# A change to a kernel

A Trainium2 kernel in raw Bass. Each change is traced through the code before it is run; then its result is given, and at the end why.

## The inputs

From the reference program:

~~~python
D_MODEL = 1024
BATCH = 1
SEQ = 512
DEPTH = 2
N_A_LAYERS = DEPTH // 2
N_B_LAYERS = DEPTH - N_A_LAYERS
SSM_EXPAND = 2
D_INNER = SSM_EXPAND * D_MODEL
SSM_HEAD_DIM = 64
SSM_HEADS = D_INNER // SSM_HEAD_DIM
SSM_GROUPS = 4
SSM_STATE = 128
CONV_WIDTH = 4
CHUNK = 256
CONV_DIM = D_INNER + 2 * SSM_GROUPS * SSM_STATE
SSM_IN_DIM = D_INNER + CONV_DIM + SSM_HEADS
MLA_HEADS = 16
QK_NOPE = 64
QK_ROPE = 32
V_HEAD = 64
Q_LORA = 384
KV_LORA = 256
ROPE_BASE = 10000.0
Q_BLOCK = 128
MLA_IN_DIM = Q_LORA + MLA_HEADS * V_HEAD
EPS = 1e-6
DEPTH_2 = 1
CHUNK_2 = 128
A_WIDTH = D_MODEL
A_HEADS = 8
A_HEAD_DIM = A_WIDTH // A_HEADS
B_WIDTH = D_MODEL
B_GROUPS = 16
B_GROUP_DIM = B_WIDTH // B_GROUPS
CONV_WIDTH_2 = 3
D_FF = ((8 * D_MODEL // 3 + 127) // 128) * 128
N_IN = 2 * A_WIDTH + 3 * B_WIDTH + 2 * D_MODEL
_drawn_inputs = setup_inputs
def setup_inputs(seed=0):
    out = dict(first_inputs(seed))
    for name, value in second_inputs(seed + 1).items():
        if name != "x":
            out[name + "_2"] = value
    return out
def setup_inputs(seed=0):
    import zlib
    import numpy as np
    out = dict(_drawn_inputs(seed))
    spreads = {}
    factors = {'g_pre': 3.906,
     'ssm_conv_b': 4.161,
     'ssm_g_out': 6.064,
     'kv_g_in': 8.0,
     'kv_g_latent': 8.0,
     'mla_g_q': 8.0,
     'g_final': 82.313,
     'sgu_norm_2': 100.375,
     'sgu_b_2': 92.041,
     'ffn2_norm_2': 20.116,
     'ssm_D': 2.926,
     'ffn1_norm_2': 8.0,
     'mix_norm_2': 3.879,
     'conv_w_2': 3.138,
     'w_proj_b_2': 3.172}
    for name, (base, spread) in spreads.items():
        noise = np.random.default_rng([zlib.crc32(name.encode()), seed]).standard_normal(out[name].shape)
        drawn = base * np.exp(spread * noise) if base else spread * noise
        out[name] = __import__('jax').numpy.asarray(drawn.astype(out[name].dtype))
    for name, factor in factors.items():
        out[name] = (out[name] * factor).astype(out[name].dtype)
    return out
~~~

## The kernel

This version passes the check below. Parts that the changes do not touch are left out, as marked.

~~~python
from collections import defaultdict
from contextlib import ExitStack
import numpy as np
import concourse.bass as bass
from concourse import mybir
F32 = mybir.dt.float32
F32R = mybir.dt.float32r
BF16 = mybir.dt.bfloat16
I32 = mybir.dt.int32
ACT = mybir.ActivationFunctionType
ALU = mybir.AluOpType
AX = mybir.AxisListType
D = 1024
S = 512
KT = D // 128
EPS = 1e-6
FT = 22
NR = 4
# ... lines 19 to 24 stand in the diff
PI = float(np.float32(np.pi)) - 2e-7
OFF = [0, 512, 896, 1152]
# ... lines 27 to 34 left out
def vec_columns():
    at, out = 0, {}
    for name, n in VECS:
        out[name] = (at, n)
        at += n
    return out, at
# ... lines 41 to 65 stand in the diff
    seq += [("mla_in", n) for n in MLA_ORDER]
    seq += [("ukv_v", n) for n in range(2)]
# ... lines 68 to 88 left out
OUT_PARTS = {13: [(0, 0), (0, 1)], 14: [(0, 2), (0, 3), (0, 4)], 15: [(0, 5), (1, 0), (1, 1)],
             16: [(1, 2), (1, 3), (1, 4), (1, 5)], 17: [(0, 6), (1, 6)],
# ... lines 91 to 104 stand in the diff
        del gates[:]
        steps.append(("tile", n, mine, side))
        for what, m in mine:
            if what == "zgate" and m % 4 == 3:
                due.append((no + 1, ("gfold", m // 4)))
                due.append((no + 2, ("gsum", m // 4)))
# ... lines 111 to 159 stand in the diff
    tail = {0: [("gfold", 3)], 1: [x[1] for x in due] + [("gsum", 3)], 5: [("gscale", 3)]}
    return steps, gates, tail
def turn_pieces():
    rest, out = 2 * np.pi, []
    for _ in range(4):
# ... lines 165 to 173 left out
    def next(self):
        self.n += 1
        return self.h, self.n
# ... lines 177 to 180 left out
    def up(self):
        self.n += 1
        return self.h
# ... lines 184 to 187 left out
    def wait_ge(self, sem, value):
        if self.met.get(sem.name, 0) < value:
            self.met[sem.name] = value
            self.engine.wait_ge(sem, value)
class Banks:
    def __init__(self):
        self.bank, self.full, self.empty, self.before, self.top = {}, {}, {}, {}, {}
    def place(self, key, bank, full, empty):
        self.bank[key], self.full[key], self.empty[key] = bank, full, empty
        self.before[key] = self.top.get(bank)
        self.top[bank] = key
class Ring:
    def __init__(self, ids):
        self.ids, self.at = ids, 0
    def next(self):
        b = self.ids[self.at % len(self.ids)]
        self.at += 1
        return b
class Squares:
    def __init__(self):
        self.slot, self.square, self.folded, self.gone = {}, {}, {}, {}
        self.n, self.turn, self.last = 0, 0, [None, None]
    def add(self, key):
        self.n += 1
        self.square[key] = self.n
# ... lines 213 to 218 left out
    def fold(self, key):
        self.folded[key] = len(self.folded) + 1
# ... lines 221 to 223 left out
def build_in(nc, dr, out, top):
    def sem(name):
        return top.enter_context(nc.semaphore(name))
    def sb(name, shape, dt=F32, stack=top, side="right"):
        return stack.enter_context(nc.sbuf_tensor(name, shape, dt, side=side))
# ... lines 229 to 232 left out
    XR = low("XR", [128, KT, S], F32R, top)
    XL = low("XL", [128, KT, S], F32R, top)
    raw = [sb(f"raw{i}", [128, 1024]) for i in range(NR)]
    H = sb("H", [128, KT, S])
    SQ = [sb(f"SQ{i}", [128, S]) for i in range(2)]
    ACC = sb("ACC", [128, S])
    TB = sb("TB", [128, S])
    RS = sb("RS", [128, S])
    cols, nv = vec_columns()
    vec = sb("vec", [128, nv])
    ident = sb("ident", [128, 128])
# ... lines 244 to 246 left out
    SV, SS, RN, RQ, RT, RP, GV, GW, GN = [sb(n, [128, 4]) for n in ("SV", "SS", "RN", "RQ", "RT", "RP", "GV", "GW",
                                                                     "GN")]
    gain2 = sb("gain2", [128, KT])
# ... lines 250 to 256 stand in the diff
    tri = low("tri", [128, S], F32, ph2)
    pick = low("pick", [128, 32], F32R, ph2)
    before = low("before", [128, 128], F32, ph2)
    U = [low(f"U{i}", [128, S + 3], F32, ph2) for i in range(2)]
    CV = [low(f"CV{i}", [128, S], F32, ph2) for i in range(2)]
    XD = low("XD", [128, 4, 4, 128], F32, ph2)
    CB = [low(f"CB{i}", [128, 1280], F32, ph2) for i in range(2)]
    CH = low("CH", [128, S], F32R, ph2)
    HQ = low("HQ", [128, 128], F32R, ph2)
    DT, T1, T2, T3, CM = [low(n, [128, 128], F32, ph2) for n in ("DT", "T1", "T2", "T3", "CM")]
    DTT = low("DTT", [128, 4, 32], F32, ph2)
    NCT = low("NCT", [128, 4, 32], F32, ph2)
    CMT = low("CMT", [128, 4, 32], F32, ph2)
    negA = low("negA", [128, 1], F32, ph2)
    prior = low("prior", [128, 1], F32, ph2)
# ... lines 272 to 283 left out
    QT = [low(f"QT{i}", [128, S], F32, ph) for i in range(5)]
# ... lines 285 to 293 left out
    ph = ExitStack()
# ... lines 295 to 315 left out
    HLS.append(low("ffn2HL", [128, FT, S], F32R, ph))
# ... lines 317 to 328 stand in the diff
    s_res = sem("s_res")
# ... lines 330 to 340 stand in the diff
    s_zed, s_zsilu, s_zg, s_ynorm = sem("s_zed"), sem("s_zsilu"), sem("s_zg"), sem("s_ynorm")
    s_yhi, s_ylo = sem("s_yhi"), sem("s_ylo")
    s_rotarg, s_sin, s_rot = sem("s_rotarg"), sem("s_sin"), sem("s_rot")
    s_craw, s_kr, s_krope, s_ckhi, s_cklo = [sem("s_" + n) for n in ("craw", "kr", "krope", "ckhi", "cklo")]
    s_cqhi, s_cqlo = sem("s_cqhi"), sem("s_cqlo")
    s_rk, s_tq, s_sg, s_sgs, s_v, s_vt = sem("s_rk"), sem("s_tq"), sem("s_sg"), sem("s_sgs"), sem("s_v"), sem("s_vt")
    s_qp, s_qe, s_qt, s_kh = sem("s_qp"), sem("s_qe"), sem("s_qt"), sem("s_kh")
# ... lines 348 to 356 left out
    seq = unit_order()
    unit = {name: i for i, name in enumerate(seq)}
    POOL_LO = range(unit["qa", 0], unit["qb", 3] + 1)
    DVE_HI = range(unit["qa", 0], unit["mla_out", 1] + 1)
    steps, last_gates, tail = ssm_steps()
    convs = [x[1] for x in steps if x[0] == "conv"]
    conv_no = {n: i for i, n in enumerate(convs)}
# ... lines 364 to 373 left out
    def whole(name, n):
# ... lines 375 to 383 stand in the diff
            for n in {"m1": ("m1", "m2"), "m2": ()}.get(s, (s,)):
                sq.add((n, c))
            for n in {"m1": ("m1", "m2"), "m2": ()}.get(s, (s,)):
                if c:
                    sq.fold((n, c))
# ... lines 389 to 404 stand in the diff
                    bk.place("spread x", 3, (s_spread, spreads["x"] + 1), (s_rs, 1))
                elif side == "prior":
                    bk.place("prior", 3, (s_prior, 1), (s_pv, 1))
                elif side == "flip":
                    bk.place("flip", 3, (s_flip, 1), (s_nct, 1))
# ... lines 410 to 415 stand in the diff
                    s = f"g{m[0]}"
                    bk.place("sum " + s, 3, (s_sums, sums_no[s]), (s_sv, taken[s]))
# ... lines 418 to 423 stand in the diff
        elif what == "y":
# ... lines 425 to 430 left out
    ring = Ring([0, 1, 2, 4])
# ... lines 432 to 436 left out
    ring = Ring([4, 5, 6, 0, 1])
# ... lines 438 to 465 left out
    ring = Ring([7, 1, 0])
    place_project(-1)
    ring = Ring([0, 1])
# ... lines 469 to 487 left out
    ring = Ring([4, 5, 6, 1, 2])
# ... lines 489 to 491 left out
        ring = Ring([0, 1, 2, 4, 5, 6, 7] if f == 0 else [1, 2, 4, 5, 6, 7, 0])
# ... lines 493 to 524 left out
    ring, mring = Ring([5, 6, 7]), Ring([0, 1, 2, 4])
# ... lines 526 to 530 left out
    ring = Ring([0, 1, 2, 4, 5, 6, 7])
# ... lines 532 to 574 left out
    def _(e):
# ... lines 576 to 583 left out
        def opened(key):
            old = bk.before[key]
            if old is not None:
                w.wait_ge(*bk.empty[old])
            return PB[bk.bank[key]]
        def three(o, r, l, xr, xl, first, last):
            e.matmul(o, r, xr, start=first, stop=False)
            e.matmul(o, r, xl, start=False, stop=False)
            return e.matmul(o, l, xr, start=False, stop=last)
# ... lines 593 to 599 stand in the diff
            m.then_inc(s_sums, 1)
        def spread(key):
# ... lines 602 to 607 left out
        def tile_of(key, name, n, xr, xl, k=KT, ready=None, side=None):
# ... lines 609 to 616 stand in the diff
                m = three(o[:, :], r[:, c], l[:, c], xr[:, t, :], xl[:, t, :], t == 0, t == k - 1)
            m.then_inc(s_unit, 1)
        def ssm_side(what, *m):
            if what == "xsum":
                sums("x")
            elif what == "xscale":
# ... lines 623 to 628 stand in the diff
                o = opened("flip")
                w.wait_ge(s_dt, 1)
                w.wait_ge(s_cm, 1)
                e.transpose(o[:, 0:128], DT[:, :], ident[:, :])
                e.transpose(o[:, 128:256], CM[:, :], ident[:, :]).then_inc(s_flip, 1)
            elif what == "mix":
# ... lines 635 to 637 left out
                w.wait_ge(s_silu, max(conv_no[32 + g], conv_no[36 + g]) + 1)
                e.matmul(o[:, 0:n], BC[:, 0, 128 * k:128 * k + 128], BC[:, 1, 128 * k:S], start=True,
                         stop=True).then_inc(s_mix, 1)
            elif what == "tok":
                t = m[0]
                o = opened(("tok", t))
                w.wait_ge(s_silu, conv_no[16 + t] + 1)
# ... lines 645 to 650 stand in the diff
                spread(f"g{m[0]}")
        def decays(q):
            w.wait_ge(s_chh, 1)
            w.wait_ge(s_chl, 1)
            for h in (2 * q, 2 * q + 1):
# ... lines 656 to 661 stand in the diff
            w.wait_ge(s_mul, q + 1)
# ... lines 663 to 667 left out
            m.then_inc(s_y, 1)
# ... lines 669 to 676 stand in the diff
                    heads(n)
# ... lines 678 to 698 left out
        def latents():
# ... lines 700 to 710 left out
            def side(i):
                if i == 0:
                    spread("kv")
                if i == 2:
                    sums("ck")
                if i == 5:
                    spread("ck")
                if i == 8:
                    sums("cq")
# ... lines 720 to 726 stand in the diff
                    o = opened(("v", hf, i))
# ... lines 728 to 832 left out
        def ffn(f):
            name = f"ffn{f + 1}"
            def side(j):
                if f == 0 and j == 1:
                    sums("m1", 0, "m")
                    sums("m2", 4, "m")
                if f == 0 and j == READY[0]:
                    spread("both")
                if f == 0 and j == READY[0] + 2:
                    spread("first")
                if f == 1 and j == 0:
                    sums("f2")
                if f == 1 and j == READY[1]:
# ... lines 846 to 852 stand in the diff
                    r, l = take(name + "_out", 3 * c + n)
# ... lines 854 to 893 left out
        def second_mixer():
# ... lines 895 to 929 left out
            for j in range(8):
# ... lines 931 to 933 left out
                w.wait_ge(s_yblo, 8)
# ... lines 935 to 941 stand in the diff
        ffn(0)
# ... lines 943 to 946 left out
    def _(e):
# ... lines 948 to 950 left out
        def hi():
            j = n_hi[0]
            n_hi[0] += 1
            if j >= len(seq) or j in DVE_HI:
                return
            w.wait_ge(s_hi, j)
            w.wait_ge(s_raw[j % NR], 16 * (j // NR + 1))
            if j >= NS:
                w.wait_ge(s_unit, j - NS + 1)
            e.activation(wr[j % NS][:, 0:width(j)], raw[j % NR][:, 0:width(j)], ACT.Copy).then_inc(s_hi, 1)
        def square(key, src, gain=1.0):
            i = sq.slot.get(key)
            if i is None:
                e.activation(accs[key[0]][:, :], src, ACT.Square, scale=gain).then_inc(s_sq, 1)
                return
            if sq.gone[key] is not None:
                w.wait_ge(*sq_gone(sq.gone[key]))
            e.activation(SQ[i][:, :], src, ACT.Square, scale=gain).then_inc(s_sq, 1)
# ... lines 969 to 973 left out
        def gate(what, n):
            if what == "cgate":
                i = conv_no[n]
                dst = YN[:, n - 16, :] if n < 32 else BC[:, (n - 32) // 4, :]
                w.wait_ge(s_conv, i + 1)
                if n >= 32 and n % 4:
                    w.wait_ge(s_mix, 4 * (n % 4))
                e.activation(dst, CV[i % 2][:, :], ACT.Silu).then_inc(s_silu, 1)
            elif what == "zgate":
                w.wait_ge(s_zg, n + 1)
                if n % 4 == 0 and n >= 8:
                    w.wait_ge(s_sums, sums_no[f"g{n // 4 - 2}"])
                square((f"g{n // 4}", n % 4), YN[:, n, :])
        def side(what, *m):
            if what == "prior":
                w.wait_ge(s_cm, 1)
                e.activation(HQ[:, :], CM[:, :], ACT.Copy).then_inc(s_hq, 1)
                w.wait_ge(s_hq, 1)
# ... lines 992 to 1000 stand in the diff
                w.wait_ge(*bk.full["decay", h])
                w.wait_ge(s_nct, 1)
                if q >= 2:
                    w.wait_ge(s_y, q - 1)
# ... lines 1005 to 1015 left out
        def y_hi(t):
            w.wait_ge(s_ynorm, t + 1)
            e.activation(YR[:, t, :], YN[:, t, :], ACT.Copy).then_inc(s_yhi, 1)
# ... lines 1019 to 1022 left out
                x_hi(n, H[:, n, :], col(gain, n))
        def first_mixer():
# ... lines 1025 to 1050 stand in the diff
                if k == 0:
                    for x in last_gates:
# ... lines 1053 to 1173 left out
        def second_mixer():
# ... lines 1175 to 1200 left out
            for j in range(8):
# ... lines 1202 to 1208 left out
                e.activation(MG[:, 0, j, :], CW[j % 2][:, :], ACT.Copy).then_inc(s_mghi, 1)
            for n in range(8):
# ... lines 1211 to 1216 stand in the diff
        w.wait_ge(s_vec, 16)
# ... lines 1218 to 1227 stand in the diff
        attention()
        ffn(0, "mix_norm")
# ... lines 1230 to 1239 left out
    def _(e):
# ... lines 1241 to 1243 left out
        def lo():
            j = n_lo[0]
            n_lo[0] += 1
            if j >= len(seq):
                return
            if j in DVE_HI:
                w.wait_ge(s_hi, j)
                w.wait_ge(s_raw[j % NR], 16 * (j // NR + 1))
                w.wait_ge(s_unit, j - NS + 1)
                e.tensor_copy(wr[j % NS][:, 0:width(j)], raw[j % NR][:, 0:width(j)]).then_inc(s_hi, 1)
            if j in POOL_LO:
                return
            w.wait_ge(s_lo, j)
            w.wait_ge(s_hi, j + 1)
            e.tensor_tensor(wl[j % NS][:, 0:width(j)], raw[j % NR][:, 0:width(j)],
                            wr[j % NS][:, 0:width(j)].bitcast(F32), ALU.subtract).then_inc(s_lo, 1)
        def fold(*key):
            w.wait_ge(s_sq, sq.square[key])
            acc = accs[key[0]]
            if key[1] > 1:
                w.wait_ge(s_fold, sq.folded[key[0], key[1] - 1])
            i = sq.slot[key]
            e.tensor_tensor(acc[:, :], acc[:, :], SQ[i][:, :], ALU.add).then_inc(s_fold, 1)
# ... lines 1267 to 1276 left out
        def newton(dst, done, k=slice(0, 4)):
# ... lines 1278 to 1290 left out
        def root(key, n=D):
# ... lines 1292 to 1295 left out
        def row_scale(key):
            b = bk.bank["spread " + key]
            w.wait_ge(*bk.full["spread " + key])
            e.tensor_copy(RS[:, :], PB[b][:, :]).then_inc(s_rs, 1)
        def sum_of(key, n):
            w.wait_ge(*bk.full["sum " + key])
            if key != "g0":
# ... lines 1303 to 1336 stand in the diff
            if what == "xsum":
# ... lines 1338 to 1340 left out
            elif what == "prior":
                w.wait_ge(*bk.full["prior"])
                e.tensor_copy(prior[:, :], PB[3][:, 0:1]).then_inc(s_pv, 1)
                w.wait_ge(s_pv, 1)
                e.tensor_scalar(CM[:, :], CM[:, :], prior[:, 0:1], None, ALU.add).then_inc(s_cm, 1)
                w.wait_ge(s_hq, 1)
                e.tensor_tensor(T1[:, :], CM[:, :], HQ[:, :].bitcast(F32), ALU.subtract).then_inc(c.up(), 1)
                w.wait_ge(c.h, c.n)
# ... lines 1349 to 1361 stand in the diff
                w.wait_ge(*bk.full["mix", g, k])
                e.tensor_tensor(CB[g % 2][:, OFF[k]:OFF[k] + n], PB[bk.bank["mix", g, k]][:, 0:n], tri[:, 0:n],
                                ALU.mult).then_inc(s_cb, 1)
# ... lines 1365 to 1378 left out
            elif what == "gscale":
                key = f"spread g{m[0]}"
                w.wait_ge(*bk.full[key])
# ... lines 1382 to 1393 stand in the diff
            e.tensor_scalar(cv, u[:, 0:S], col("conv_w", 4 * ch), col("conv_b", ch), ALU.mult, ALU.add).then_inc(c.up(), 1)
            for k in range(1, 4):
                w.wait_ge(c.h, c.n)
                e.scalar_tensor_tensor(out=cv, in0=u[:, k:k + S], scalar=col("conv_w", 4 * ch + k), in1=cv, op0=ALU.mult,
                                       op1=ALU.add).then_inc(then(s_conv, k == 3), 1)
# ... lines 1399 to 1401 left out
        def residual(stage, n, key, half=False):
# ... lines 1403 to 1447 left out
            yield
# ... lines 1449 to 1471 stand in the diff
                    w.wait_ge(s_cb, 4 * g + 4)
# ... lines 1473 to 1478 left out
                elif what == "y":
                    w.wait_ge(*bk.full["y", n])
# ... lines 1481 to 1487 stand in the diff
                    for x in last_gates:
# ... lines 1489 to 1723 left out
        def second_mixer():
# ... lines 1725 to 1813 left out
            for n in range(8):
                lo()
                residual(3, n, ("mx", n))
                after_residual(n, "f2", 6, "ffn2_norm")
# ... lines 1818 to 1832 stand in the diff
        latents()
# ... lines 1834 to 1841 left out
            e.scalar_tensor_tensor(out=H[:, 7, tk], in0=PB[bk.bank["last", p]][:, tk], scalar=0.5, in1=H[:, 7, tk],
                                   op0=ALU.mult, op1=ALU.add).then_inc(s_res, 1)
# ... lines 1844 to 1863 left out
    def _(e):
        w = Waits(e)
# ... lines 1866 to 1880 stand in the diff
                        channel_multiplier=-1).then_inc(s_const, 1)
        for i, d in enumerate((32, 64, 96)):
            if i:
                w.wait_ge(s_const, 11 + i)
            e.affine_select(out=before[:, :], in_=before[:, :], compare_op=ALU.not_equal, fill=1.0, base=-d,
                            pattern=[[1, 128]], channel_multiplier=-1).then_inc(s_const, 1)
        e.affine_select(out=mneg[:, :], in_=mneg[:, :], compare_op=ALU.is_ge, fill=BIG, base=0, pattern=[[-1, 128]],
                        channel_multiplier=1).then_inc(s_const, 1)
        e.affine_select(out=pick[:, :], in_=pick[:, :].bitcast(F32), compare_op=ALU.not_equal, fill=1.0, base=0,
                        pattern=[[-1, 32]], channel_multiplier=1).then_inc(s_const, 1)
        w.wait_ge(s_const, 16)
        e.affine_select(out=pick[:, :], in_=pick[:, :].bitcast(F32), compare_op=ALU.not_equal, fill=1.0, base=-32,
                        pattern=[[-1, 32]], channel_multiplier=1).then_inc(s_const, 1)
# ... lines 1894 to 1914 stand in the diff
                w.wait_ge(s_spread, spreads[key])
            e.tensor_scalar(dst[:, :].bitcast(I32), GV[:, :].bitcast(I32), -0.5, float(0x5F3759DF), ALU.mult,
                            ALU.add).then_inc(c.up(), 1)
# ... lines 1918 to 1930 left out
def lhs_tiles(w, cols):
    k = w.shape[0] // 128
    w = w[:, cols].reshape(k, 128, -1, 128)
    return np.ascontiguousarray(w.transpose(2, 1, 0, 3)).reshape(w.shape[2], 128, k * 128)
# ... lines 1935 to 1938 left out
def lay_out(inputs):
# ... lines 1940 to 1947 stand in the diff
        lhs_tiles(w, np.arange(512, 1024)).reshape(4, 128, 2, 1024).transpose(0, 2, 1, 3)).reshape(8, 128, 1024)
# ... lines 1949 to 1951 left out
    f["mla_in"] = lhs_tiles(z["mla_w_in"][0], np.arange(1408))
    up = z["kv_w_up"].reshape(256, 16, 128)
    f["ukv_v"] = rows_of(np.ascontiguousarray(up[:, :, 64:]).reshape(256, 1024), 512)
    base = np.arange(16)[:, None] * 96
    at = []
    for g in range(4):
        last = base[4 * g + 3] + np.arange(96)
# ... lines 1959 to 1978 left out
    def fold(a):
        return a.reshape(-1, 128).T
# ... lines 1981 to 1998 left out
    dr = {}
    for n, a in f.items():
        dt = I32 if n == "positions" else F32
        dr[n] = nc.dram_tensor("in_" + n, a.shape, dt, kind="ExternalInput").ap()
    out = nc.dram_tensor("out_0", (8, 128, 512), F32, kind="ExternalOutput").ap()
    for n in ("ffn1_out", "ffn2_out"):
        dr[n] = Units(dr[n])
# ... lines 2006 to 2021 left out
~~~

## The check

Each version is built for the chip and then run in the instruction-level simulator with its race detector on. The run must end, and the outputs must be finite and agree with the reference within bounds. A version can fail by a data race, a semaphore race, a deadlock, NaN or inf, wrong values, a read of memory that it has not written, or a refusal by the build. The simulator fills memory that was never written with NaN and refuses most reads of bytes that still belong to an earlier tile.

## Change 1, to the kernel above

~~~diff
--- before.py
+++ after.py
@@ -19,6 +19,7 @@
 NS = 3
 AHEAD = NS - 1
 N_CONST = 17
+EARLY = [32, 36, 16, 17, 18, 0, 1, 19, 2]
 BIG = -3.0e38
 SCALE = 96 ** -0.5
 MAGIC = 12582912.0
@@ -41,25 +42,23 @@
 def conv_units(g):
     return [32 + g, 36 + g] + [16 + 4 * g + j for j in range(4)]
 def pair_units():
-    z, out = 0, []
-    for g in range(4):
-        rest = conv_units(g + 1) if g < 3 else []
-        for j in range(4):
-            mine = []
-            for i in range(2):
-                if rest and not (i == 1 and j % 2 == 1):
-                    mine.append(rest.pop(0))
-                else:
-                    mine.append(z)
-                    z += 1
-            out.append(mine)
+    rest = [n for g in (1, 2, 3) for n in conv_units(g)]
+    z, out = 3, []
+    for q in range(1, 16):
+        mine = []
+        for i in range(2):
+            if rest and not (i == 1 and q % 2 == 1):
+                mine.append(rest.pop(0))
+            else:
+                mine.append(z)
+                z += 1
+        out.append(mine)
     return out
 def unit_order():
-    seq = [("ssm_in", 40)]
-    seq += [("ssm_in", n) for n in conv_units(0)]
+    seq = [("ssm_in", n) for n in EARLY]
     for units in pair_units():
         seq += [("ssm_in", n) for n in units]
-    seq += [("ssm_in", 14), ("ssm_in", 15)]
+    seq += [("ssm_in", 15)]
     seq += [("ssm_out_a", k) for k in range(8)]
     seq += [("ssm_out_b", n) for n in range(8)]
     seq += [("kv_down", k) for k in range(4)]
@@ -91,14 +90,15 @@
              18: [(2, 0), (2, 1), (2, 2), (2, 3), (0, 7), (1, 7), (2, 4), (2, 5), (2, 6), (2, 7)]}
 def ssm_steps():
     steps, due, gates, no = [], [], [], 0
-    def tile(n):
+    waiting, last = [], -1
+    def tile(n, early=()):
         nonlocal no
         no += 1
         now = [x for x in due if x[0] <= no]
-        side = []
+        side = list(early)
         for x in now:
             due.remove(x)
-            side.append(x[1])
+            side.append((7, x[1]))
             if x[1][0] == "gsum":
                 due.append((no + 3, ("gscale", x[1][1])))
         mine = gates[:]
@@ -111,49 +111,67 @@
     def conv(n):
         steps.append(("conv", n))
         gates.append(("cgate", n))
-        if n < 32:
-            wait = 2 if n >= 20 else 3
-            due.append((no + wait + (n == 16), ("tok", n - 16)))
-        elif n >= 36:
+        if 20 <= n < 32:
+            due.append((no + 2, ("tok", n - 16)))
+        elif n >= 37:
             g = n - 36
-            wait = 2 if g else 3
-            due.append((no + wait, ("mix", g, 0)))
-            due.append((no + wait, ("mix", g, 1)))
-            due.append((no + wait + 1, ("mix", g, 2)))
+            due.append((no + 2, ("mix", g, 0)))
+            due.append((no + 2, ("mix", g, 1)))
+            due.append((no + 3, ("mix", g, 2)))
             due.append((no + 4, ("mix", g, 3)))
+    def zed(n):
+        steps.append(("zed", n))
+        waiting.append(n)
+        meet()
+    def meet():
+        while waiting and waiting[0] <= last:
+            gates.append(("zgate", waiting.pop(0)))
+    def y(q):
+        nonlocal last
+        steps.append(("y", q))
+        last = q
+        meet()
     def unit(n):
         tile(n)
         if n < 16:
-            steps.append(("zed", n))
-            gates.append(("zgate", n))
+            zed(n)
         else:
             conv(n)
-    early = conv_units(0)
-    tile(40)
-    due.append((2, ("xsum",)))
-    due.append((3, ("xscale",)))
-    tile(early[0])
-    tile(early[1])
-    steps.append(("dt", 0))
-    gates.append(("dtsum", 0))
-    due.append((6, ("prior",)))
-    conv(early[0])
-    conv(early[1])
-    due.append((7, ("flip",)))
-    for n in early[2:]:
-        unit(n)
-    steps.append(("decay", 0))
-    for q, (one, two) in enumerate(pair_units()):
-        if q == 0:
-            unit(one)
+    tile(32)
+    steps.append(("dtraw", 0))
+    tile(36, [(5, ("xsum",))])
+    tile(16, [(1, ("xscale",))])
+    steps.append(("dt", 1))
+    conv(32)
+    steps.append(("dt", 2))
+    tile(17)
+    conv(36)
+    tile(18, [(7, ("prior",))])
+    steps.append(("evict", 16))
+    tile(0, [(7, ("flip",))])
+    tile(1, [(1, ("mix", 0, 0)), (1, ("mix", 0, 1)), (2, ("spread", 0)), (4, ("mix", 0, 2)), (5, ("mix", 0, 3))])
+    steps.append(("near", 0))
+    conv(16)
+    zed(0)
+    zed(1)
+    tile(19, [(5, ("spread", 1)), (6, ("tok", 0))])
+    steps.append(("near", 1))
+    steps.append(("mul", 0))
+    conv(17)
+    tile(2)
+    zed(2)
+    y(0)
+    conv(18)
+    due += [(10, ("tok", 1)), (12, ("tok", 2)), (14, ("tok", 3))]
+    for q, (one, two) in enumerate(pair_units(), 1):
         steps.append(("mul", q))
-        if q > 0:
-            unit(one)
+        unit(one)
+        if q == 1:
+            conv(19)
         if q < 15:
             steps.append(("decay", q + 1))
         unit(two)
-        steps.append(("y", q))
-    unit(14)
+        y(q)
     steps.append(("ysplit", 0))
     steps.append(("ysplit", 1))
     unit(15)
@@ -250,7 +268,8 @@
     PB = [top.enter_context(nc.psum_tensor(f"pb{i}", [128, S], F32)) for i in range(8)]
     ph = ExitStack()
     YN = sb("YN", [128, 16, S], F32, ph)
-    SZ = [sb(f"SZ{i}", [128, S], F32, ph) for i in range(2)]
+    SZ = [sb(f"SZ{i}", [128, S], F32, ph) for i in range(3)]
+    DW = sb("DW", [128, KT, 32], F32, ph)
     ph2 = ExitStack()
     LL = [low(f"LL{i}", [128, 2, 1664], F32, ph2) for i in range(2)]
     BC = low("BC", [128, 2, S], F32, ph2)
@@ -317,12 +336,14 @@
     GAS.append([low(f"ffn2GA{i}", [128, S], F32, ph) for i in range(2)])
     UPS.append([low(f"ffn2UP{i}", [128, S], F32, ph) for i in range(2)])
     ph.close()
+    xsq = [ACC[:, :], SQ[0][:, :], SQ[1][:, :], CV[0][:, :], CV[1][:, :], TB[:, :], CB[0][:, 0:512], CB[0][:, 512:1024]]
     X, Kk, C = [SZ[1][:, 128 * i:128 * i + 128] for i in range(3)]
     def col(name, i=0):
         at = cols[name][0] + i
         return vec[:, at:at + 1]
     s_raw = [sem(f"s_raw{i}") for i in range(NR)]
     s_x = [sem(f"s_x{i}") for i in range(KT)]
+    s_dw = sem("s_dw")
     s_vec, s_pos, s_bias, s_ws, s_out = sem("s_vec"), sem("s_pos"), sem("s_bias"), sem("s_ws"), sem("s_out")
     s_hi, s_lo, s_unit = sem("s_hi"), sem("s_lo"), sem("s_unit")
     s_xhi, s_xlo = sem("s_xhi"), sem("s_xlo")
@@ -330,11 +351,12 @@
     s_sq, s_fold, s_sums, s_sv = sem("s_sq"), sem("s_fold"), sem("s_sums"), sem("s_sv")
     s_groot, s_root, s_spread, s_rs, s_vroot = [sem("s_" + n) for n in ("groot", "root", "spread", "rs", "vroot")]
     s_const, s_warm = sem("s_const"), sem("s_warm")
+    s_xsq, s_xall = sem("s_xsq"), sem("s_xall")
     a_step, v_step, g_step = Chain(sem("s_act_step")), Chain(sem("s_dve_step")), Chain(sem("s_pool_step"))
-    s_dtev, s_dtabs, s_dtexp, s_dtrec, s_dtrelu, s_dt = [sem("s_dt" + n) for n in ("ev", "abs", "exp", "rec", "relu", "")]
+    s_dww, s_dtraw, s_dtev, s_dtabs, s_dtexp, s_dt = [sem("s_dt" + n) for n in ("w", "raw", "ev", "abs", "exp", "")]
     s_nega, s_cum, s_prior, s_pv = sem("s_nega"), sem("s_cum"), sem("s_prior"), sem("s_pv")
     s_cm, s_hq, s_chh, s_chl = sem("s_cm"), sem("s_hq"), sem("s_chh"), sem("s_chl")
-    s_flip, s_nct = sem("s_flip"), sem("s_nct")
+    s_flip, s_nct, s_cmt = sem("s_flip"), sem("s_nct"), sem("s_cmt")
     s_u, s_conv, s_silu = sem("s_u"), sem("s_conv"), sem("s_silu")
     s_mix, s_cb, s_tok, s_xd = sem("s_mix"), sem("s_cb"), sem("s_tok"), sem("s_xd")
     s_dec, s_ll, s_mul, s_y, s_yn = sem("s_dec"), sem("s_ll"), sem("s_mul"), sem("s_y"), sem("s_yn")
@@ -375,9 +397,9 @@
         return s_unit, unit[name, n] + 1
     def tile_x(stage, t):
         return 8 * stage + t + 1
-    sizes = {"x": 8, "g0": 4, "g1": 4, "g2": 4, "g3": 4, "kv": 8, "ck": 2, "cq": 3, "m1": 8, "m2": 8, "mx": 8, "f2": 8,
+    sizes = {"g0": 4, "g1": 4, "g2": 4, "g3": 4, "kv": 8, "ck": 2, "cq": 3, "m1": 8, "m2": 8, "mx": 8, "f2": 8,
              "fin": 7}
-    accs = {n: TB if n in ("g1", "g3", "m2") else ACC for n in sizes}
+    accs = {n: TB if n in ("g1", "g3", "m2") else ACC for n in ("x", *sizes)}
     sq = Squares()
     for s in sizes:
         for c in range(sizes[s]):
@@ -389,16 +411,18 @@
     def sq_gone(key):
         return s_fold, sq.folded[key]
     bk = Banks()
-    ring, tring, cring = Ring([0, 1, 4, 5, 6, 7]), Ring([2, 3]), Ring([4, 5])
+    ring, tring, cring = Ring([4, 5, 0, 1, 7, 6, 0, 3, 0]), Ring([2, 3]), Ring([4, 5])
     for what, n, *more in steps:
         if what == "tile":
+            if n == 2:
+                tring = Ring([2, 7])
             if n == 33:
-                ring, tring = Ring([0, 1]), Ring([2, 7])
-            if n == 14:
+                ring = Ring([1, 0])
+            if n == 15:
                 tring = Ring([2])
-            empty = (s_dtev, 1) if n == 40 else (s_zed, n + 1) if n < 16 else (s_u, conv_no[n] + 1)
+            empty = (s_zed, n + 1) if n < 16 else (s_u, conv_no[n] + 1)
             bk.place(("p", n), ring.next(), whole("ssm_in", n), empty)
-            for side, *m in more[1]:
+            for _, (side, *m) in more[1]:
                 if side == "xsum":
                     bk.place("sum x", 3, (s_sums, sums_no["x"]), (s_sv, taken["x"]))
                 elif side == "xscale":
@@ -410,6 +434,9 @@
                 elif side == "mix":
                     i = 4 * m[0] + m[1] + 1
                     bk.place(("mix", m[0], m[1]), tring.next(), (s_mix, i), (s_cb, i))
+                elif side == "spread":
+                    for h in (2 * m[0], 2 * m[0] + 1):
+                        bk.place(("decay", h), cring.next(), (s_dec, h + 1), (s_ll, h + 1))
                 elif side == "tok":
                     bk.place(("tok", m[0]), tring.next(), (s_tok, m[0] + 1), (s_xd, m[0] + 1))
                 elif side == "gsum":
@@ -418,6 +445,8 @@
                 elif side == "gscale":
                     s = f"g{m[0]}"
                     bk.place("spread " + s, tring.next(), (s_spread, spreads[s] + 1), (s_ynorm, 4 * m[0] + 4))
+        elif what == "dtraw":
+            bk.place("dt", 2, (s_dtraw, 1), (s_dtev, 1))
         elif what == "decay":
             for h in (2 * n, 2 * n + 1):
                 bk.place(("decay", h), cring.next(), (s_dec, h + 1), (s_ll, h + 1))
@@ -593,7 +622,11 @@
         def sums(key, at=0, bank=None):
             b = "sum " + (key if bank is None else bank)
             o = opened(b) if at == 0 else PB[bk.bank[b]]
-            w.wait_ge(s_fold, sq.folded[key, sizes[key] - 1])
+            if key == "x":
+                w.wait_ge(s_const, 3)
+                w.wait_ge(s_xall, 1)
+            else:
+                w.wait_ge(s_fold, sq.folded[key, sizes[key] - 1])
             for i in range(4):
                 m = e.matmul(o[:, at + i:at + i + 1], accs[key][:, 128 * i:128 * i + 128], ones[:, 0:1], start=True,
                              stop=True)
@@ -609,8 +642,8 @@
             o = opened(key)
             r, l = take(name, n)
             for t in range(k):
-                if t == k - 1 and side is not None:
-                    side()
+                if side is not None:
+                    side(t)
                 if ready is not None:
                     w.wait_ge(ready[0], ready[1] + t + 1)
                 c = slice(128 * t, 128 * t + 128)
@@ -623,6 +656,7 @@
                 spread("x")
             elif what == "prior":
                 o = opened("prior")
+                w.wait_ge(s_const, N_CONST)
                 w.wait_ge(s_cum, 1)
                 e.matmul(o[:, 0:1], before[:, :], CM[:, 127:128], start=True, stop=True).then_inc(s_prior, 1)
             elif what == "flip":
@@ -645,6 +679,8 @@
                 for i in range(4):
                     f = e.transpose(o[:, 128 * i:128 * i + 128], YN[:, t, 128 * i:128 * i + 128], ident[:, :])
                 f.then_inc(s_tok, 1)
+            elif what == "spread":
+                decays(m[0])
             elif what == "gsum":
                 sums(f"g{m[0]}")
             elif what == "gscale":
@@ -656,6 +692,15 @@
                 o = opened(("decay", h))
                 e.matmul(o[:, :], pick[:, h:h + 1].to_broadcast([128, 128]), CH[:, :], start=True,
                          stop=True).then_inc(s_dec, 1)
+        def step_sizes():
+            o = opened("dt")
+            w.wait_ge(s_dww, 1)
+            for t in range(KT):
+                w.wait_ge(s_x[t], 16)
+                for q in range(4):
+                    m = e.matmul(o[32 * q:32 * q + 32, 0:128], DW[:, t, :], H[:, t, 128 * q:128 * q + 128], start=t == 0,
+                                 stop=t == KT - 1)
+            m.then_inc(s_dtraw, 1)
         def heads(q):
             j = q % 4
             y = opened(("y", q))
@@ -669,8 +714,10 @@
         def first_mixer():
             for what, n, *more in steps:
                 if what == "tile":
-                    tile_of(("p", n), "ssm_in", n, XR, XL, ready=(s_xlo, 0) if n == 40 else None,
-                            side=lambda: [ssm_side(*x) for x in more[1]])
+                    tile_of(("p", n), "ssm_in", n, XR, XL, ready=(s_xlo, 0) if n == 32 else None,
+                            side=lambda t: [ssm_side(*x) for at, x in more[1] if at == t])
+                elif what == "dtraw":
+                    step_sizes()
                 elif what == "decay":
                     decays(n)
                 elif what == "y":
@@ -720,7 +767,7 @@
                 if i == 10:
                     spread("cq")
             for i, n in enumerate(MLA_ORDER):
-                tile_of(("mi", n), "mla_in", n, XR, XL, ready=(s_xlo, 16), side=lambda: side(i))
+                tile_of(("mi", n), "mla_in", n, XR, XL, ready=(s_xlo, 16), side=lambda t: side(i) if t == 7 else None)
             w.wait_ge(s_cklo, 2)
             for hf in range(2):
                 for i in range(4):
@@ -846,7 +893,7 @@
                     spread("f2")
             for j in range(2 * FT):
                 tile_of((name, j % 2, j // 2), name + "_in", FT * (j % 2) + j // 2, XR, XL,
-                        ready=(s_xlo, 32 if f == 0 else 48), side=lambda: side(j))
+                        ready=(s_xlo, 32 if f == 0 else 48), side=lambda t: side(j) if t == 7 else None)
             for c in range(KT if f == 0 else KT - 1):
                 o = opened((name, 2, c))
                 for n in range(3):
@@ -935,7 +982,6 @@
                 tile_of(("proj", j, 1), "proj_b", j, YB[:, 0], YB[:, 1])
             for n in range(8):
                 tile_of(("mx", n), "mix_out", n, MG[:, 0], MG[:, 1], ready=(s_mglo, 0))
-        w.wait_ge(s_const, N_CONST)
         first_mixer()
         latents()
         attention()
@@ -992,9 +1038,14 @@
                 for q in range(4):
                     o = e.activation(CH[0:32, 128 * q:128 * q + 128], HQ[32 * q:32 * q + 32, :].bitcast(F32), ACT.Copy)
                 o.then_inc(s_chh, 1)
+            elif what == "flip":
+                w.wait_ge(*bk.full["flip"])
+                e.activation(CMT[:, :, :].rearrange("p a b -> p (a b)"), PB[3][:, 128:256], ACT.Copy).then_inc(c.up(), 1)
+                w.wait_ge(c.h, c.n)
+                e.activation(NCT[:, :, :].rearrange("p a b -> p (a b)"), CMT[:, :, :].rearrange("p a b -> p (a b)"),
+                             ACT.Copy, scale=-1.0)
+                e.activation(DTT[:, :, :].rearrange("p a b -> p (a b)"), PB[3][:, 0:128], ACT.Copy).then_inc(s_nct, 1)
         def decays(q):
-            if q:
-                hi()
             for h in (2 * q, 2 * q + 1):
                 v = LL[q % 2][:, h % 2, :]
                 o = PB[bk.bank["decay", h]]
@@ -1025,26 +1076,28 @@
             done = False
             for what, n, *more in steps:
                 if what == "tile":
-                    if n != 40 and not done:
+                    if n != 32 and not done:
                         hi()
                     done = False
                     for x in more[0]:
                         gate(*x)
-                    for x in more[1]:
+                    for _, x in more[1]:
                         side(*x)
-                elif what == "dt":
+                elif what == "dt" and n == 1:
                     w.wait_ge(s_dtabs, 1)
                     e.activation(T1[:, :], T1[:, :], ACT.Exp, scale=-1.0).then_inc(s_dtexp, 1)
                 elif what == "zed":
-                    i = n % 2
+                    i = n % 3
                     w.wait_ge(s_zed, n + 1)
                     e.activation(SZ[i][:, :], SZ[i][:, :], ACT.Silu).then_inc(s_zsilu, 1)
+                elif what == "near":
+                    decays(n)
                 elif what == "decay":
+                    hi()
+                    done = True
                     decays(n)
-                    done = n > 0
                 elif what == "ysplit":
-                    w.wait_ge(*whole("ssm_in", 14))
-                    w.wait_ge(s_zed, 15)
+                    w.wait_ge(s_y, 16)
                     y_hi(n)
             for k in range(8):
                 hi()
@@ -1211,6 +1264,7 @@
                 hi()
                 after_residual(3, n, "f2", 6, "ffn2_norm")
         e.dma_start(vec[:, :], dr["vec"]).then_inc(s_vec, 16)
+        e.dma_start(DW[:, :, :], dr["dt_w"]).then_inc(s_dw, 16)
         w.wait_ge(s_warm, 1)
         e.activation(RQ[:, :], RQ[:, :], ACT.Square)
         hi()
@@ -1218,10 +1272,11 @@
         for t in range(KT):
             w.wait_ge(s_x[t], 16)
             x_hi(t, H[:, t, :], col("g_pre0", t))
+        for t in range(KT):
+            if t == 2:
+                hi()
+            e.activation(xsq[t], H[:, t, :], ACT.Square).then_inc(s_xsq, 1)
         hi()
-        hi()
-        for t in range(KT):
-            square(("x", t), H[:, t, :])
         e.activation(negA[:, :], col("A_log"), ACT.Exp).then_inc(c.up(), 1)
         first_mixer()
         latents()
@@ -1303,34 +1358,51 @@
                 w.wait_ge(s_groot, rooted[key][1] - 1)
             e.tensor_scalar(GV[:, :], PB[bk.bank["sum " + key]][:, 0:4], 1.0 / n, EPS, ALU.mult, ALU.add).then_inc(s_sv, 1)
         def softplus():
-            b = PB[bk.bank["p", 40]]
-            w.wait_ge(*bk.full["p", 40])
+            b = PB[bk.bank["dt"]]
+            w.wait_ge(*bk.full["dt"])
             w.wait_ge(s_rs, 1)
             for q in range(4):
                 r, k = slice(32 * q, 32 * q + 32), slice(128 * q, 128 * q + 128)
-                m = e.tensor_tensor(DT[r, :], b[r, k], RS[r, k], ALU.mult)
+                m = e.tensor_tensor(DT[r, :], b[r, 0:128], RS[r, k], ALU.mult)
             m.then_inc(s_dtev, 1)
             w.wait_ge(s_dtev, 1)
             e.tensor_scalar(DT[:, :], DT[:, :], col("dt_bias"), None, ALU.add).then_inc(c.up(), 1)
             w.wait_ge(c.h, c.n)
             e.scalar_tensor_tensor(out=T1[:, :], in0=DT[:, :], scalar=-1.0, in1=DT[:, :], op0=ALU.mult,
                                    op1=ALU.max).then_inc(s_dtabs, 1)
+        def softplus_end():
             w.wait_ge(s_dtexp, 1)
             e.tensor_scalar(T2[:, :], T1[:, :], 2.0, None, ALU.add).then_inc(c.up(), 1)
             w.wait_ge(c.h, c.n)
-            e.reciprocal(T3[:, :], T2[:, :]).then_inc(s_dtrec, 1)
+            e.reciprocal(T3[:, :], T2[:, :]).then_inc(c.up(), 1)
+            e.tensor_scalar(DT[:, :], DT[:, :], 0.0, None, ALU.max)
+            w.wait_ge(c.h, c.n)
+            e.tensor_tensor(T1[:, :], T1[:, :], T3[:, :], ALU.mult).then_inc(c.up(), 1)
+            w.wait_ge(c.h, c.n)
+            e.tensor_tensor(T2[:, :], T1[:, :], T1[:, :], ALU.mult).then_inc(c.up(), 1)
+            w.wait_ge(c.h, c.n)
+            e.tensor_scalar(T3[:, :], T2[:, :], 1.0 / 13, None, ALU.mult).then_inc(c.up(), 1)
+            for k in range(5, 0, -1):
+                w.wait_ge(c.h, c.n)
+                e.scalar_tensor_tensor(out=T3[:, :], in0=T3[:, :], scalar=1.0 / (2 * k + 1), in1=T2[:, :], op0=ALU.add,
+                                       op1=ALU.mult).then_inc(c.up(), 1)
+            w.wait_ge(c.h, c.n)
+            e.scalar_tensor_tensor(out=T3[:, :], in0=T3[:, :], scalar=1.0, in1=T1[:, :], op0=ALU.add,
+                                   op1=ALU.mult).then_inc(c.up(), 1)
+            w.wait_ge(c.h, c.n)
+            e.scalar_tensor_tensor(out=DT[:, :], in0=T3[:, :], scalar=2.0, in1=DT[:, :], op0=ALU.mult,
+                                   op1=ALU.add).then_inc(s_dt, 1)
+            w.wait_ge(s_dt, 1)
+            e.tensor_scalar(T1[:, :], DT[:, :], negA[:, 0:1], None, ALU.mult)
+            e.memset(T2[:, :], 1.0).then_inc(c.up(), 1)
+            w.wait_ge(c.h, c.n)
+            e.tensor_tensor_scan(CM[:, :], T2[:, :], T1[:, :], 0.0, ALU.mult, ALU.add).then_inc(s_cum, 1)
         def gate(what, n):
-            if what == "dtsum":
-                w.wait_ge(s_dt, 1)
-                e.tensor_scalar(T1[:, :], DT[:, :], negA[:, 0:1], None, ALU.mult)
-                e.memset(T2[:, :], 1.0).then_inc(c.up(), 1)
-                w.wait_ge(c.h, c.n)
-                e.tensor_tensor_scan(CM[:, :], T2[:, :], T1[:, :], 0.0, ALU.mult, ALU.add).then_inc(s_cum, 1)
-            elif what == "zgate":
+            if what == "zgate":
                 yn = YN[:, n, :]
                 w.wait_ge(s_zsilu, n + 1)
                 w.wait_ge(s_yn, n + 1)
-                e.tensor_tensor(yn, yn, SZ[n % 2][:, :], ALU.mult).then_inc(s_zg, 1)
+                e.tensor_tensor(yn, yn, SZ[n % 3][:, :], ALU.mult).then_inc(s_zg, 1)
                 if n % 4 >= 2:
                     fold(f"g{n // 4}", n % 4 - 1)
         def side(what, *m):
@@ -1349,13 +1421,6 @@
                 for q in range(4):
                     o = e.tensor_copy(CH[32:64, 128 * q:128 * q + 128], T1[32 * q:32 * q + 32, :])
                 o.then_inc(s_chl, 1)
-            elif what == "flip":
-                w.wait_ge(*bk.full["flip"])
-                o = PB[3]
-                e.tensor_copy(DTT[:, :, :].rearrange("p a b -> p (a b)"), o[:, 0:128])
-                e.tensor_copy(CMT[:, :, :].rearrange("p a b -> p (a b)"), o[:, 128:256])
-                e.tensor_scalar(NCT[:, :, :].rearrange("p a b -> p (a b)"), o[:, 128:256], -1.0, None,
-                                ALU.mult).then_inc(s_nct, 1)
             elif what == "mix":
                 g, k = m
                 n = S - 128 * k
@@ -1382,12 +1447,16 @@
                 for t in range(4 * m[0], 4 * m[0] + 4):
                     e.scalar_tensor_tensor(out=YN[:, t, :], in0=YN[:, t, :], scalar=col("g_out", t),
                                            in1=PB[bk.bank[key]][:, :], op0=ALU.mult, op1=ALU.mult).then_inc(s_ynorm, 1)
+        def evict(n):
+            w.wait_ge(*bk.full["p", n])
+            w.wait_ge(s_rs, 1)
+            e.tensor_tensor(U[conv_no[n] % 2][:, 3:3 + S], PB[bk.bank["p", n]][:, :], RS[:, :],
+                            ALU.mult).then_inc(s_u, 1)
         def conv(n):
             i, ch = conv_no[n], n - 16
             u, cv = U[i % 2], CV[i % 2][:, :]
-            w.wait_ge(*bk.full["p", n])
-            w.wait_ge(s_rs, 1)
-            e.tensor_tensor(u[:, 3:3 + S], PB[bk.bank["p", n]][:, :], RS[:, :], ALU.mult).then_inc(s_u, 1)
+            if n != 16:
+                evict(n)
             w.wait_ge(s_u, i + 1)
             if i >= 2:
                 w.wait_ge(s_silu, i - 1)
@@ -1449,23 +1518,28 @@
         def first_mixer():
             for what, n, *more in steps:
                 if what == "tile":
-                    if n != 40:
-                        for x in more[0]:
-                            gate(*x)
+                    for x in more[0]:
+                        gate(*x)
+                    if n not in (32, 16):
                         lo()
-                    for x in more[1]:
+                    for _, x in more[1]:
                         side(*x)
+                    if n == 16:
+                        lo()
                 elif what == "dt":
-                    softplus()
-                    w.wait_ge(c.h, c.n)
-                    w.wait_ge(s_dtrec, 1)
-                    e.tensor_scalar(DT[:, :], DT[:, :], 0.0, None, ALU.max).then_inc(s_dtrelu, 1)
+                    if n == 1:
+                        softplus()
+                    else:
+                        softplus_end()
+                        w.wait_ge(s_const, N_CONST)
+                elif what == "evict":
+                    evict(n)
                 elif what == "conv":
                     conv(n)
                 elif what == "zed":
                     key = ("p", n)
                     w.wait_ge(*bk.full[key])
-                    e.tensor_tensor(SZ[n % 2][:, :], PB[bk.bank[key]][:, :], RS[:, :], ALU.mult).then_inc(s_zed, 1)
+                    e.tensor_tensor(SZ[n % 3][:, :], PB[bk.bank[key]][:, :], RS[:, :], ALU.mult).then_inc(s_zed, 1)
                 elif what == "mul":
                     g = n // 4
                     w.wait_ge(s_ll, 2 * n + 2)
@@ -1481,7 +1555,7 @@
                     e.scalar_tensor_tensor(out=YN[:, n, :], in0=YN[:, n, :], scalar=col("ssm_D", n), in1=PB[6][:, :],
                                            op0=ALU.mult, op1=ALU.add).then_inc(s_yn, 1)
                 elif what == "ysplit":
-                    w.wait_ge(*whole("ssm_in", 14))
+                    w.wait_ge(s_y, 16)
                     y_lo(n)
             for k in range(8):
                 if k == 0:
@@ -1818,15 +1892,17 @@
         e.memset(RQ[:, :], 0.0).then_inc(s_warm, 1)
         lo()
         w.wait_ge(s_vec, 16)
-        w.wait_ge(s_const, N_CONST)
         for i in range(2):
             e.memset(U[i][:, 0:3], 0.0).then_inc(c.up(), 1)
         for t in range(KT):
             x_lo(0, t, H[:, t, :], col("g_pre0", t))
         lo()
+        for t in range(1, KT):
+            if t > 1:
+                w.wait_ge(c.h, c.n)
+            w.wait_ge(s_xsq, t + 1)
+            e.tensor_tensor(ACC[:, :], ACC[:, :], xsq[t], ALU.add).then_inc(s_xall if t == KT - 1 else c.up(), 1)
         lo()
-        for t in range(1, KT):
-            fold("x", t)
         w.wait_ge(a_step.h, 1)
         e.tensor_scalar(negA[:, :], negA[:, :], -1.0, None, ALU.mult).then_inc(c.up(), 1)
         first_mixer()
@@ -1866,15 +1942,21 @@
         c = g_step
         e.memset(ident[:, :], 0.0).then_inc(s_const, 1)
         e.memset(ones[:, :], 1.0).then_inc(s_const, 1)
+        w.wait_ge(s_const, 2)
+        e.affine_select(out=ident[:, :], in_=ident[:, :], compare_op=ALU.not_equal, fill=1.0, base=0,
+                        pattern=[[-1, 128]], channel_multiplier=1).then_inc(s_const, 1)
+        g = cols["g_pre0"][0]
+        w.wait_ge(s_vec, 16)
+        w.wait_ge(s_dw, 16)
+        e.tensor_tensor(DW[:, :, :], DW[:, :, :], vec[:, g:g + KT].unsqueeze(2).to_broadcast([128, KT, 32]),
+                        ALU.mult).then_inc(s_dww, 1)
         e.memset(tri[:, :], 1.0).then_inc(s_const, 1)
         e.memset(identb[:, :], 0.0).then_inc(s_const, 1)
         e.memset(before[:, :], 0.0).then_inc(s_const, 1)
         e.memset(mneg[:, :], 0.0).then_inc(s_const, 1)
         e.memset(pick[:, :].bitcast(F32), 0.0).then_inc(s_const, 1)
         e.memset(CH[:, :].bitcast(F32), 0.0).then_inc(s_const, 1)
-        w.wait_ge(s_const, 8)
-        e.affine_select(out=ident[:, :], in_=ident[:, :], compare_op=ALU.not_equal, fill=1.0, base=0,
-                        pattern=[[-1, 128]], channel_multiplier=1).then_inc(s_const, 1)
+        w.wait_ge(s_const, 9)
         e.affine_select(out=identb[:, :], in_=identb[:, :], compare_op=ALU.not_equal, fill=1.0, base=0,
                         pattern=[[-1, 128]], channel_multiplier=1).then_inc(s_const, 1)
         e.affine_select(out=tri[:, :], in_=tri[:, :], compare_op=ALU.is_ge, fill=0.0, base=0, pattern=[[1, S]],
@@ -1894,21 +1976,6 @@
         def mul(o, a, b):
             w.wait_ge(c.h, c.n)
             e.tensor_tensor(o[:, :], a[:, :], b[:, :], ALU.mult).then_inc(c.up(), 1)
-        w.wait_ge(s_dtrec, 1)
-        e.tensor_tensor(T1[:, :], T1[:, :], T3[:, :], ALU.mult).then_inc(c.up(), 1)
-        mul(T2, T1, T1)
-        w.wait_ge(c.h, c.n)
-        e.tensor_scalar(T3[:, :], T2[:, :], 1.0 / 13, None, ALU.mult).then_inc(c.up(), 1)
-        for k in range(5, 0, -1):
-            w.wait_ge(c.h, c.n)
-            e.tensor_scalar(T3[:, :], T3[:, :], 1.0 / (2 * k + 1), None, ALU.add).then_inc(c.up(), 1)
-            mul(T3, T3, T2)
-        w.wait_ge(c.h, c.n)
-        e.tensor_scalar(T3[:, :], T3[:, :], 1.0, 2.0, ALU.add, ALU.mult).then_inc(c.up(), 1)
-        mul(T3, T3, T1)
-        w.wait_ge(s_dtrelu, 1)
-        w.wait_ge(c.h, c.n)
-        e.tensor_tensor(DT[:, :], T3[:, :], DT[:, :], ALU.add).then_inc(s_dt, 1)
         for key, dst in (("g0", GN), ("g1", GN), ("g2", GN), ("g3", GN), ("ck", RT), ("cq", GN)):
             w.wait_ge(s_sv, taken[key])
             if key in ("g1", "g2", "g3"):
@@ -1940,8 +2007,8 @@
     z = {n: np.asarray(a) for n, a in inputs.items()}
     f = {}
     w = z["ssm_w_in"][0]
-    dtc = np.tile(np.arange(5120, 5152), 4)
-    f["ssm_in"] = lhs_tiles(w, np.concatenate([np.arange(5120), dtc]))
+    f["ssm_in"] = lhs_tiles(w, np.arange(5120))
+    f["dt_w"] = np.ascontiguousarray(w[:, 5120:5152].reshape(8, 128, 32).transpose(1, 0, 2))
     w = z["ssm_w_out"][0]
     f["ssm_out_a"] = rows_of(w[:, 0:512], 512)
     f["ssm_out_b"] = np.ascontiguousarray(
~~~

### Trace

1. Hunks in order.
- `EARLY` (9 units), `pair_units`, `unit_order`: the order of the input tiles changes, and tile 40 goes.
- `ssm_steps`: sides carry a position t, `due` counts change, steps `dtraw`, `evict` and `near` appear, and so does a side `spread`.
- Buffers: `SZ` has three, `DW` is new (1024 B per partition), and `xsq` borrows ACC, SQ, CV, TB and CB[0].
- Semaphores: `s_dw`, `s_dww`, `s_dtraw`, `s_xsq`, `s_xall`, `s_cmt` are added; `s_dtrec` and `s_dtrelu` go.
- `sizes` loses "x". Bank rings are rewritten; "dt" sits on bank 2.
- PE: `sums("x")` waits for `s_const` 3 and `s_xall`; `step_sizes` is new; the opening wait for `N_CONST` goes.
- ACT: flip eviction moves here; squares of x go to `xsq`; a DMA loads `DW`.
- DVE: softplus moves in from Pool; `evict` is split off; gate and lo order changes.
- Pool: constants are reordered, `DW` is scaled, the softplus series is removed.
- `lay_out`: `ssm_in` has 40 tiles, `dt_w` is new.

2. Does the unit list cover all 40 tiles? `rest` has 18 entries: 33, 37, 20, 21, 22, 23, 34, 38, and so on. q=1 gives [33, 3], since `i == 1 and q % 2 == 1` picks z. q=2 gives [37, 20], q=3 [21, 4], q=4 [22, 23], q=5 [34, 5], q=12 takes the last two of `rest`. Then q=13 gives [9, 10], q=14 [11, 12], q=15 [13, 14], and 15 follows. That is 9 + 30 + 1 = 40, the same list as `seq`. Coverage is complete.

3. Squares of x. ACT writes `xsq[t]` and raises `s_xsq`. DVE waits for t+1 before each add, and for `c.h` from t=2 on; t=7 raises `s_xall`. At t=1 the wait is 2, so ACC (t=0) is there too. Later DVE writes to CV and CB[0] follow these reads behind DVE's wait in `root` for PE's sums, which wait for `s_xall`. ACT's later write of ACC for g0 comes after `s_zg`, which lies behind `s_rs`, itself behind PE's reading of ACC. Ordered.

4. Constants. The Pool counts are ident 1, ones 2, ident select 3, tri 4, identb 5, before 6, mneg 7, pick 8, CH 9, `wait 9`, identb 10, tri 11, before 12, 13, 14, mneg 15, pick 16, 17. The waits `11 + i` are 12 and 13, and the last is 16, so they still fit. PE's prior waits for `N_CONST` before it reads `before`; flip, tok and decays come later in PE's stream. DVE waits for it at dt 2, before `tri` in mix.

5. `step_sizes`. `DW[:, t, :]` gives 32 columns to partitions 32q of bank 2, so the four groups lie in four quadrants. By the Trainium skill's PSUM page, `first_mm` clears bank × quadrant, so start at t=0 for each q does not clear another's bits. The writer of `DW` is the DMA (`s_dw`), then Pool (`s_dww`), and PE waits for `s_dww` and `s_x[t]`. The operands are SBUF fp32 and the start partitions 0/32/64/96 are allowed.

6. Weight conversion at the start. ACT calls hi three times before `first_mixer`, DVE calls lo three times. At tile 36, hi(3) needs `s_unit` 1, which tile 32 gives. DVE's lo(3) needs `s_hi` 4. At tile 16, hi(4) needs `s_unit` 2. Tile 36 holds xsum at t=5, which needs `s_xall`, already reachable. Tile 16's xscale at t=1 needs DVE's root, which is in DVE's tile 36 step; DVE takes xscale before its `lo()`. No cycle there.

7. Early convolution. `conv_no` is 32:0, 36:1, 16:2, 17:3. `evict(16)` raises `s_u` third, and `conv(16)` waits for 3. U[0] was last read by conv(32), earlier on DVE. Mix (0,0) needs `s_silu` 2, given by ACT's gates at tiles 17 and 18. Mix (0,1) opens bank 3 after flip, which waits for `s_nct` 1, raised by ACT at tile 0. All four g=0 mixes are sides of tile 1, so `s_cb` reaches 4 before `("mul", 0)`. This group runs.

8. Flip on ACT: the CMT copy is waited for, then NCT, then DTT raising `s_nct`. ACT is FIFO. Whether DVE's tok waits for `s_nct` stands in omitted lines and cannot be judged.

9. Next, do the mixes of g=1 arrive before `("mul", 4)`? The tile counter `no` goes 32:1, 36:2, 16:3, 17:4, 18:5, 0:6, 1:7, 19:8, 2:9, 33:10, 3:11, 37:12, 20:13, 21:14, 4:15, 22:16. `unit(37)` calls `tile(37)` and then `conv(37)`, so `no` is 12 inside `conv`. The appended entries are (14, mix 1 0), (14, mix 1 1), (15, mix 1 2) and, by `due.append((no + 4, ("mix", g, 3)))`, (16, mix 1 3).

10. An entry becomes a side of the first tile with `x[0] <= no`, so mix (1,3) goes to tile 22, `no` = 16. The loop body is `steps.append(("mul", q))` and then `unit(one)`. For q=4 the step list reads ("mul", 4), ("tile", 22, ... mix 1 3). The mul therefore stands before the tile that holds the last mix.

11. On DVE, the mul branch has `w.wait_ge(s_ll, 2 * n + 2)` and then, at the branch's own indent, `w.wait_ge(s_cb, 4 * g + 4)`. With n=4, g=1 this asks for 8. `s_cb` is raised only by DVE's mix side, once per mix: 4 from g=0, then (1,0), (1,1), (1,2) make 7. The eighth lies in DVE's own later tile 22 step. DVE waits for its own later instruction.

12. Could anything else raise `s_cb`? The printed increments are only the `.then_inc(s_cb, 1)` of the mix multiply. Could the old order have had this? Old q=0 was [33, 37], and mul(4) came after the whole of q=3, so all four mixes were done by then. The slack was removed by moving 37 to q=2: 12 + 4 = 16 equals the first tile of q=4, (q−1)·2 + 10. The same recurs for g=2: unit 38 at `no` 20, mix (2,3) at 24, `mul(8)` before tile 24.

13. Remaining places. toks 1, 2, 3 are due at 10, 12, 14, before y(1), y(2), y(3). Ring banks: bank 0 serves 16, 1, 2 with their empties raised earlier on DVE. SZ with n % 3 has the waiting gates 0, 1, 2 held until y; y(0) frees gate 0 before zed 3 at q=1. `s_cmt` is unused, which is harmless. The space growth is about 3 KiB and the total cannot be formed.

14. Weighing: the stall at `("mul", 4)` is in one in-order stream and holds on every schedule. With DVE stopped at `s_cb` 8, PE's heads(4) waits for `s_mul` 5, ACT soon stops too, and the run cannot end. The unseen DVE wait for DTT is only a possible race and looks less likely. The forecast is a deadlock.

Verdict before the run: it deadlocks (chance of passing: 5 in 100).

### Result

The version deadlocked.

~~~text
DeadlockException: Deadlock detected!
simulate(): machine quiescent with 53 timeline(s) still parked — deadlock:
  core 0 I-12595: parked on SemWait { wait: SyncWait { sync_type: semaphore, id: 161, ant_name: Some("s_cb"), wait_mode: sem_ge_imm, wait_value: Some(8), wait_reg: None }, receive_overhead_ns: 7 }
  core 0 I-1321: parked on SemWait { wait: SyncWait { sync_type: semaphore, id: 166, ant_name: Some("s_mul"), wait_mode: sem_ge_imm, wait_value: Some(5), wait_reg: None }, receive_overhead_ns: 29 }
[cut]
~~~

## Trying a fix

Steps 9 to 12 found this. I-12595, parked on `s_cb` 8, is DVE's `("mul", 4)`; I-1321, on `s_mul` 5, is PE's `heads(4)`. Each of groups 1 to 3 needs its fourth mix one tile earlier, which one due offset supplies. The message is cut.

~~~diff
--- before.py
+++ after.py
@@ -119,5 +119,5 @@
             due.append((no + 2, ("mix", g, 1)))
             due.append((no + 3, ("mix", g, 2)))
-            due.append((no + 4, ("mix", g, 3)))
+            due.append((no + 3, ("mix", g, 3)))
     def zed(n):
         steps.append(("zed", n))
~~~

The fourth mixes now fall at tile counts 15, 23 and 31, before `mul` 4, 8 and 12 at 16, 24 and 32. Placement, PE and DVE share the order from `steps`, and the mix counts still rise in order. Tile 15 gains a third side, with tok 4 behind two mixes on banks 2 and 7, whose evictions need nothing later. Later groups and the tail, hidden by the stall, and left-out waits remain the risk. Chance of passing: 84 in 100.

The patched version passed the check.

The run confirms that the due offset of 3 closes the wait in all three groups; the patched version was not run on a chip. The patch cures the fault: the fourth mix is now multiplied before the `mul` that counts it. It gives up only the one-tile spacing between the third and fourth mix of groups 1 to 3, and no part of the change. No other printed place needs mending.

## Why change 1 failed

The deciding rule comes from the code: a wait cannot precede its only producer on one in-order stream. Before the change, unit 37 was tile 9, so mix (1,3) fell due at tile 13, in q=2, and `("mul", 4)` came after tile 15. The Trainium skill's PSUM page calls VectorE's queue strict FIFO, so a chip would hang too (not run).

The trace in hindsight. The forecast of a deadlock was right. Steps 9 to 11 decided it, and the result confirms both waits, including the one that step 14 named on PE.

Step 12's recurrence for g=2 recounts correctly but was not reached by the failing run, which stops at g=1. The same recount gives g=3: unit 39 at 28, the last mix at 32, `("mul", 12)` ahead of that tile. The patched version moves these two as well.

Step 8 left open whether DVE waits for `s_nct` before it reads `DTT`, on omitted lines. The deadlock does not settle this. The patch does not touch it, and the patched version runs without a reported race. The space total in step 13 also rested on unprinted allocations; both versions built far enough to be simulated.

To carry over. When a hand-built schedule interleaves units in a new order, compute for each deferred item the step in which it falls due. Where one engine's stream holds both that item and the step that waits for its count, check that the item comes first, for every group and not only the first.
